# A change to a kernel

A Trainium2 kernel in raw Bass. Each change is traced through the code before it is run; then its result is given, and at the end why.

## The inputs

From the reference program:

~~~python
D_MODEL = 1024
BATCH = 1
SEQ = 256
DEPTH = 2
CHUNK = 64
N_A = DEPTH // 2
N_B = DEPTH - N_A
N_DENSE = (DEPTH + 1) // 2
N_MOE = DEPTH // 2
CONV_WIDTH = 31
HEAD_DIM = 64
N_HEADS = D_MODEL // HEAD_DIM
N_KV_HEADS = 4
GROUP = N_HEADS // N_KV_HEADS
WINDOW_CHUNKS = 2
NUM_BUCKETS = 32
MAX_DISTANCE = 128
D_FF = 2816
N_EXPERTS = 8
TOP_K = 2
D_FF_EXPERT = 3584
EPS = 1e-6
kernel_name = "yoco_conformer_swa_sink_moe"
_drawn_inputs = setup_inputs
def setup_inputs(seed: int = 0) -> dict:
    key = jax.random.key(seed)
    ks = jax.random.split(key, 32)
    f32 = jnp.float32
    def nrm(k, shape, fan_in):
        return jax.random.normal(k, shape, f32) * (fan_in ** -0.5)
    def gain(k, shape):
        return jnp.ones(shape, f32) + 0.01 * jax.random.normal(k, shape, f32)
    def small(k, shape, scale=0.01):
        return scale * jax.random.normal(k, shape, f32)
    D = D_MODEL
    return {
        "x": jax.random.normal(ks[0], (BATCH, SEQ, D), f32),
        "norm_mix_g": gain(ks[1], (DEPTH, D)),
        "norm_ffn_g": gain(ks[2], (DEPTH, D)),
        "conv_pw1_w": nrm(ks[3], (N_A, D, 2 * D), D),
        "conv_pw1_b": small(ks[4], (N_A, 2 * D)),
        "conv_dw_w": nrm(ks[5], (N_A, CONV_WIDTH, D), CONV_WIDTH),
        "conv_dw_b": small(ks[6], (N_A, D)),
        "conv_ln_g": gain(ks[7], (N_A, D)),
        "conv_ln_b": small(ks[8], (N_A, D)),
        "conv_pw2_w": nrm(ks[9], (N_A, D, D), D),
        "conv_pw2_b": small(ks[10], (N_A, D)),
        "kv_norm_g": gain(ks[11], (D,)),
        "w_k": nrm(ks[12], (D, N_KV_HEADS * HEAD_DIM), D),
        "w_v": nrm(ks[13], (D, N_KV_HEADS * HEAD_DIM), D),
        "w_q": nrm(ks[14], (N_B, D, N_HEADS * HEAD_DIM), D),
        "attn_sinks": small(ks[15], (N_B, N_HEADS), 0.5),
        "w_o": nrm(ks[16], (N_B, N_HEADS * HEAD_DIM, D), N_HEADS * HEAD_DIM),
        "rel_bias": small(ks[17], (NUM_BUCKETS, N_HEADS), 0.5),
        "ffd_w_gate": nrm(ks[18], (N_DENSE, D, D_FF), D),
        "ffd_w_up": nrm(ks[19], (N_DENSE, D, D_FF), D),
        "ffd_w_down": nrm(ks[20], (N_DENSE, D_FF, D), D_FF),
        "moe_router_w": nrm(ks[21], (N_MOE, D, N_EXPERTS), D),
        "moe_router_b": small(ks[22], (N_MOE, N_EXPERTS)),
        "moe_w_gate": nrm(ks[23], (N_MOE, N_EXPERTS, D, D_FF_EXPERT), D),
        "moe_w_up": nrm(ks[24], (N_MOE, N_EXPERTS, D, D_FF_EXPERT), D),
        "moe_w_down": nrm(ks[25], (N_MOE, N_EXPERTS, D_FF_EXPERT, D), D_FF_EXPERT),
        "final_norm_g": gain(ks[26], (D,)),
    }
def setup_inputs(seed=0):
    import zlib
    import numpy as np
    out = dict(_drawn_inputs(seed))
    spreads = {}
    factors = {'kv_norm_g': 8.0,
     'attn_sinks': 64.0,
     'final_norm_g': 31.468,
     'conv_ln_b': 2.895,
     'moe_router_b': 8.0}
    for name, (base, spread) in spreads.items():
        noise = np.random.default_rng([zlib.crc32(name.encode()), seed]).standard_normal(out[name].shape)
        drawn = base * np.exp(spread * noise) if base else spread * noise
        out[name] = __import__('jax').numpy.asarray(drawn.astype(out[name].dtype))
    for name, factor in factors.items():
        out[name] = (out[name] * factor).astype(out[name].dtype)
    return out
~~~

## The kernel

This version passes the check below. Parts that the changes do not touch are left out, as marked.

~~~python
import math
from contextlib import ExitStack
import numpy as np
import concourse.bass as bass
from concourse import mybir
P = 128
S = 256
D = 1024
TT = S // P
DC = D // P
HALF = 512
CONV = 31
CHUNK = 64
# ... lines 14 to 21 left out
EB = F_EXP // HALF
# ... lines 23 to 34 left out
U_MOE = U_O + O_UNITS
# ... lines 36 to 60 left out
def expert_units():
# ... lines 62 to 65 left out
    return [(kind, b, part) for kind, b in order for part in range(2)]
# ... lines 67 to 76 left out
def trunk(nc, x, norm_mix_g, norm_ffn_g, conv_pw1_w, conv_pw1_b, conv_dw_w, conv_dw_b, conv_ln_g,
# ... lines 78 to 81 left out
    with ctx:
        def sb(name, shape, dt=F32):
            return ctx.enter_context(nc.sbuf_tensor(name, shape, dt))
        def sem(name):
            return ctx.enter_context(nc.semaphore(name))
# ... lines 87 to 93 left out
        hnl = sb("hnl", [P, TT, D], F32R)
        yh = sb("yh", [P, D], F32R)
        yl = sb("yl", [P, D], F32R)
        pick = sb("pick", [P, TT, P], F32R)
        placeT = sb("placeT", [P, S], F32R)
        gate_slot = sb("gate_slot", [P, 1])
        xg_rows = sb("xg_rows", [P, D])
# ... lines 101 to 104 left out
        gB = sb("gB", [P, D])
        rw = sb("rw", [P, DC, E])
        nsinks = sb("nsinks", [P, HEADS])
        X = sb("X", [P, TT, D])
# ... lines 109 to 118 left out
        rstd = sb("rstd", [P, 5, TT])
        mhalf = sb("mhalf", [P, TT])
        eps = sb("eps", [P, 1])
        warm = sb("warm", [P, 2])
        small = sb("small", [P, 236])
        tab = sb("tab", [P, 64], I32)
        PB = [ctx.enter_context(nc.psum_tensor(f"bank{b}", [P, HALF], F32)) for b in range(8)]
        scratch = nc.dram_tensor("bias_scratch", [HEADS, CHUNK, DELTAS], F32).ap()
        hT = R1[:, :].rearrange("p (k s) -> p k s", k=DC)
        hTh, hTl = (part[:, CHUNK:].rearrange("p (k s) -> p k s", k=DC) for part in (high, low))
# ... lines 129 to 156 left out
        xgh = low[:, CHUNK:CHUNK + D].rearrange("p (k s) -> p k s", k=DC)
        xgl = low[:, CHUNK + D:CHUNK + 2 * D].rearrange("p (k s) -> p k s", k=DC)
        hn = prob[:, :, :, :, :].rearrange("p b t h k -> p b (t h k)")
        hnh = high[:, CHUNK:CHUNK + TT * D].rearrange("p (t d) -> p t d", t=TT)
        hrT = R2[:, 0:2048].rearrange("p (k s) -> p k s", k=DC)
        act = R3[:, 0:512]
        pickg = R3[:, 1280:1536].rearrange("p (t s) -> p t s", t=TT)
        iota = R3[:, 2816:3072]
# ... lines 165 to 171 left out
        logit, best, first, second = by_tile(0), by_tile(16), by_tile(32), by_tile(48)
        bestf, mask, rankm, comb = by_tile(64), by_tile(80), by_tile(96), by_tile(112)
        gap, gexp, g1, g2 = col(128, 2), col(130, 2), col(132, 2), col(134, 2)
# ... lines 175 to 225 left out
        k_evicted = sem("k_evicted")
        v_evicted = sem("v_evicted")
        kv_pads = sem("kv_pads")
        router_in = sem("router_in")
        scores_done = sem("scores_done")
        biased = sem("biased")
        nmax_ready = sem("nmax_ready")
        exp_done = sem("exp_done")
        rden_ready = sem("rden_ready")
        prob_ready = sem("prob_ready")
        pT_done = sem("pT_done")
        pT_act = sem("pT_act")
        pv_done = sem("pv_done")
        o_ready = sem("o_ready")
        hn_ready = sem("hn_ready")
        hnh_ready = sem("hnh_ready")
        hnl_ready = sem("hnl_ready")
        hrT_done = sem("hrT_done")
        hrT_act = sem("hrT_act")
        hrT_dve = sem("hrT_dve")
        logits_done = sem("logits_done")
        dgap = sem("gap_ready")
# ... lines 248 to 253 stand in the diff
        rows_ready = sem("rows_ready")
        gathered = sem("gathered")
        xgh_ready = sem("xgh_ready")
        xgl_ready = sem("xgl_ready")
        gates_ready = sem("gates_ready")
        counts_done = sem("counts_done")
        rwg_ready = sem("rwg_ready")
        nsinks_ready = sem("nsinks_ready")
        bias_cut = sem("bias_cut")
        q_high = sem("q_high")
        q_low = sem("q_low")
        q_ready = sem("q_ready")
        h_high = sem("h_high")
        h_low = sem("h_low")
        facth_ready = sem("facth_ready")
        factl_ready = sem("factl_ready")
        oh_ready = sem("oh_ready")
        wh_ready = sem("wh_ready")
        wl_ready = sem("wl_ready")
        halves_used = sem("halves_used")
        ath_ready = sem("ath_ready")
        place_done = sem("place_done")
# ... lines 276 to 297 left out
        dense_at = {u: U_FFD + n for n, u in enumerate(dense_units())}
        expert_at = {u: U_MOE + n for n, u in enumerate(expert_units())}
# ... lines 300 to 321 left out
        def _(sp):
# ... lines 323 to 332 left out
            for j in range(4):
                load(U_PW1 + 2 * j, pw1[:, :, 256 * j:256 * j + 256], 8)
                load(U_PW1 + 2 * j + 1, pw1[:, :, D + 256 * j:D + 256 * j + 256], 8)
# ... lines 336 to 346 left out
            for n, (kind, i) in enumerate(dense_units()):
# ... lines 348 to 364 left out
            def load_pass(i, e):
                for u, (kind, b, part) in enumerate(expert_units()):
                    n = U_MOE + u
                    split_done(sp, n - RING, 1, i)
                    if kind == "d":
                        dst = slot(n).rearrange("p (k f) -> p k f", k=2)
                        src = md[bass.ds(e, 1), :, 4 * b + 2 * part:4 * b + 2 * part + 2, :]
                    else:
                        dst = slot(n).rearrange("p (k f) -> p k f", k=4)
                        src = (mg if kind == "g" else mu)[bass.ds(e, 1), :, 4 * part:4 * part + 4,
                                                          HALF * b:HALF * (b + 1)]
# ... lines 376 to 387 left out
            for t in range(TT):
                for half in range(2):
                    cols = slice(half * HALF, (half + 1) * HALF)
# ... lines 391 to 394 left out
        def _(pool):
            pool.memset(ident[:, :], 0.0).then_inc(consts, 1)
            pool.memset(ones[:, :], 1.0 / D).then_inc(consts, 1)
            pool.memset(mhalf[:, :], -0.5).then_inc(consts, 1)
            pool.memset(eps[:, :], EPS).then_inc(consts, 1)
# ... lines 400 to 403 left out
            def root(n, t):
                pool.wait_ge(ms_ready, TT * n + t + 1)
                pool.tensor_tensor(rstd[:, n, t:t + 1], ms[:, n, t:t + 1], mhalf[:, t:t + 1],
# ... lines 407 to 425 left out
            pool.iota(iota_i, pattern=[[1, S]], base=0, channel_multiplier=0).then_inc(consts, 1)
# ... lines 427 to 435 left out
                              ap=[[DELTAS - 1, CHUNK], [CHUNK * DELTAS, GROUP], [1, BAND]])
                for r in range(2):
                    for t in range(TT):
                        pool.dma_start(bias[64 * r:64 * r + 64, g % 2, t, :, :], src).then_inc(bias_in[g], 16)
            def cut_bias(g):
                pool.wait_ge(bias_in[g], 64)
                pool.memset(bias[0:64, g % 2, 0, :, 0:CHUNK], -1e30).then_inc(bias_cut, 1)
            load_bias(0)
            load_bias(1)
            cut_bias(0)
            cut_bias(1)
            for g in range(KV_HEADS):
                pool.wait_ge(rden_ready, g + 1)
                for t in range(TT):
                    pool.tensor_tensor(prob[:, g % 2, t], prob[:, g % 2, t],
                                       spread(softm[:, g, 5, t, :].rearrange("p (h a) -> p h a", a=1), 2, BAND),
                                       ALU.mult).then_inc(prob_ready, 1)
                if g < 2:
                    pool.wait_ge(biased, 2 * g + 2)
                    load_bias(g + 2)
                    cut_bias(g + 2)
            for t in range(TT):
# ... lines 458 to 463 stand in the diff
        def _(sa):
            vectors = [(CV_MIX0, norm_mix_g.rearrange("l (k p) -> (l k) p", p=P)),
                       (CV_FFN0, norm_ffn_g.rearrange("l (k p) -> (l k) p", p=P)),
                       (CV_KV, kv_norm_g.rearrange("(k p) -> k p", p=P)),
                       (CV_PW1B, conv_pw1_b.rearrange("l (k p) -> (l k) p", p=P)),
                       (CV_DWB, conv_dw_b.rearrange("l (k p) -> (l k) p", p=P)),
                       (CV_LNG, conv_ln_g.rearrange("l (k p) -> (l k) p", p=P)),
                       (CV_LNB, conv_ln_b.rearrange("l (k p) -> (l k) p", p=P))]
            for r, src in vectors:
                sa.dma_start(cvrows[r:r + src.shape[0], :], src).then_inc(params_in, 16)
            def norm_square(n, t, junk):
                if n == 0:
                    sa.wait_ge(x_in[t], 16)
                else:
                    sa.wait_ge(x_upd, 4 * (n - 1) + 2 * (t + 1))
                sa.activation(junk[:, t * D:(t + 1) * D], X[:, t, :], ACT.Square,
                              accum_out=ss[:, n, t:t + 1]).then_inc(squares, 1)
            def norm_squares(n, junk):
                for t in range(TT):
                    norm_square(n, t, junk)
            def norm_out(n, dst, gain):
                for k in (0, 1, 4, 5):
# ... lines 486 to 490 left out
            tap_list = list(enumerate(matrix_taps()))
# ... lines 492 to 520 left out
            sa.activation(warm[:, 0:1], eps[:, 0:1], ACT.Sqrt).then_inc(tables, 1)
            for t in range(TT):
                for part, (lo, hi) in enumerate(((0, DVE_CHUNKS), (DVE_CHUNKS, DC))):
                    sa.wait_ge(vc_ready, 2 * t + part + 1)
                    sa.activation(tokens(sq[:, lo:hi, :], t), tokens(vA if part == 0 else vB, t),
                                  ACT.Square).then_inc(sq_ready, 1)
            for t in range(TT):
                sa.wait_ge(var_done, t + 1)
                sa.activation(ln_std[:, t * P:(t + 1) * P], PB[3 - t][:, 0:P], ACT.Sqrt,
                              bias=eps[:, 0:1]).then_inc(std_ready, 1)
            sa.activation(warm[:, 1:2], eps[:, 0:1], ACT.Silu).then_inc(tables, 1)
            for t in range(TT):
                for c in range(DC):
                    sa.wait_ge(vn_ready, 2 * t + (1 if c < DVE_CHUNKS else 2))
                    sa.activation(tokens(sq[:, c, :], t), tokens(v_chunk(c), t), ACT.Silu,
# ... lines 536 to 557 left out
            for i in range(FB):
# ... lines 559 to 561 left out
                sa.activation(fsil[:, i % 2, :], PB[4][:, :], ACT.Silu).then_inc(fsil_ready, 1)
# ... lines 563 to 605 left out
            exps(0)
            queries(2)
            high_parts(U_O)
            exps(1)
            queries(3)
            probs_T(0)
            high_parts(U_O + 1)
            probs_T(1)
            exps(2)
            exps(3)
            probs_T(2)
            high_parts(U_O + 2)
            probs_T(3)
            high_parts(U_O + 3)
            high_parts(expert_at["g", 0, 0])
            def router_in_T(t):
                sa.wait_ge(hrT_done, t + 1)
                sa.copy(tokens(hrT[:, 0:4, :], t), PB[4 + 2 * t][:, :].rearrange("p (k s) -> p k s", k=4))\
                    .then_inc(hrT_act, 1)
            def token_high(t):
                sa.wait_ge(hn_ready, t + 1)
                sa.wait_ge(rstd_ready, 3 * TT + t + 1)
# ... lines 628 to 643 stand in the diff
                    sa.wait_ge(gathered, 2 * i + q + 1)
                    sa.copy(xgh[:, 4 * q:4 * q + 4, :], PB[5 + q][:, :].rearrange("p (k s) -> p k s", k=4))\
                        .then_inc(xgh_ready, 1)
            def split_high(i, kind, b):
                for part in range(2):
                    high_parts(expert_at[kind, b, part], i)
            def silu(i, b):
                product_done(sa, expert_at["g", b, 1], i)
                sa.activation(act, PB[0][:, :], ACT.Silu).then_inc(sil_ready, 1)
            def act_high(i, b):
# ... lines 654 to 660 stand in the diff
                act_high(i, 0)
                silu(i, 1)
                split_high(i, "d", 0)
                sa.wait_ge(place_done, i + 1)
                sa.copy(placeT[:, :], PB[7][:, 0:S]).then_inc(place_ready, 1)
                sa.copy(gate_slot[:, :], PB[7][:, S:S + 1]).then_inc(place_ready, 1)
                for b in range(2, EB):
                    split_high(i, "g", b)
                    split_high(i, "u", b)
                    act_high(i, b - 1)
                    silu(i, b)
                    split_high(i, "d", b - 1)
                high_parts(expert_at["d", EB - 1, 0], i)
                act_high(i, EB - 1)
                take_rows(i + 1)
                high_parts(expert_at["d", EB - 1, 1], i)
                take_xg(i + 1)
                if not last:
                    split_high(i + 1, "g", 0)
                product_done(sa, expert_at["d", EB - 1, 1], i)
                sa.wait_ge(place_ready, 2 * i + 2)
# ... lines 682 to 689 stand in the diff
            with sa.Fori(0, final) as i:
                expert_pass(i, False)
            with sa.Fori(final, passes) as i:
                expert_pass(i, True)
            for t in range(TT):
                sa.wait_ge(x_final, t + 1)
                sa.activation(R1[:, t * D:(t + 1) * D], X[:, t, :], ACT.Square,
                              accum_out=ss[:, 4, t:t + 1]).then_inc(squares, 1)
        @block.tensor
        def _(pe):
            used = [0]
            def consume(ins):
                used[0] += 1
                ins.then_inc(units_used, 1)
            def keep_busy(bank, n):
                for _ in range(n):
                    pe.matmul(PB[bank][:, 0:P], ident[:, :], ident[:, :], start=True, stop=True)
            pe.wait_ge(consts, 6)
            keep_busy(1, 17)
            pe.wait_ge(params_in, 16 * 7)
            pe.transpose(PB[0][:, 0:CV_ROWS], cvrows, ident[0:CV_ROWS, 0:CV_ROWS]).then_inc(cv_T, 1)
            def norm_T(n):
# ... lines 712 to 754 left out
            for m, (c, w) in enumerate(matrix_taps()):
# ... lines 756 to 765 left out
            keep_busy(1, 10)
# ... lines 767 to 772 left out
            keep_busy(1, 10)
            for t in range(TT):
                for k in range(DC):
# ... lines 776 to 779 left out
                    for half in range(2):
                        mm = pe.matmul(x_bank(t, half)[:, :], tokens(sq[:, k, :], t),
                                       w[:, k % 2, half * HALF:(half + 1) * HALF], start=(k == 0),
# ... lines 783 to 787 left out
            keep_busy(7, 10)
            def three_passes(out_bank, a, b, start, stop, **kw):
                for n, (lhs, rhs) in enumerate(((a[0], b[0]), (a[1], b[0]), (a[0], b[1]))):
# ... lines 791 to 805 left out
            def row_product(n, banks, act_parts, first, last):
                order = [(h, t) for h in range(2) for t in range(TT)]
                if last:
                    order = [(h, t) for t in range(TT) for h in range(2)]
                for h, t in order:
                    if t == 0:
                        split_done(pe, n, h)
                    for half in range(2):
                        mm = three_passes(banks(t, half)[:, :],
                                          [a[:, h, t * P:(t + 1) * P] for a in act_parts],
                                          parts(n, h, slice(half * HALF, (half + 1) * HALF)),
                                          first and h == 0, last and h == 1)
                    if t == 1:
                        mm.then_inc(halves_used, 1)
                    elif last and h == 1:
# ... lines 821 to 912 left out
            values(1)
            scores(2)
            scores(3)
            out_product(0)
            out_product(1)
            values(2)
            values(3)
            out_product(2)
            out_product(3)
            for t in range(TT):
                pe.wait_ge(x_upd, B_X + 2 * (t + 1))
                for k in range(DC):
                    mm = pe.transpose(PB[4 + 2 * t + k // 4][:, k % 4 * P:(k % 4 + 1) * P], X[:, t, k * P:(k + 1) * P],
                                      ident[:, :])
                mm.then_inc(hrT_done, 1)
                if t == 0:
                    keep_busy(0, 3)
            pe.wait_ge(rwg_ready, 1)
            for t in range(TT):
                pe.wait_ge(hrT_act, t + 1)
                pe.wait_ge(hrT_dve, t + 1)
                for k in range(DC):
# ... lines 935 to 941 stand in the diff
            pe.matmul(PB[2][:, E:2 * E], tri, mask[:, 1, :], start=True, stop=False)
            pe.matmul(PB[2][:, E:2 * E], ones[:, :], mask[:, 0, :], start=False, stop=True).then_inc(rank_done, 1)
            pe.matmul(PB[3][:, 0:E], ones[:, :], mask[:, 0, :], start=True, stop=False)
            pe.matmul(PB[3][:, 0:E], ones[:, :], mask[:, 1, :], start=False, stop=True).then_inc(counts_done, 1)
            keep_busy(7, 4)
            def gather(i):
                pe.wait_ge(slots_ready, i + 1)
                for half in range(2):
                    for t in range(TT):
                        for n, part in enumerate((hnh, hnl)):
                            mm = pe.matmul(PB[5 + half][:, :], pick[:, t, :],
                                           part[:, t, half * HALF:(half + 1) * HALF],
                                           start=(t == 0 and n == 0), stop=(t == 1 and n == 1))
# ... lines 955 to 961 stand in the diff
                    mm.then_inc(gathered, 1)
            def expert_in(i, kind, b):
                bank = PB[0 if kind == "g" else 1]
                if b:
                    pe.wait_ge(sil_ready if kind == "g" else act_ready, i * EB + b)
                for part in range(2):
                    n = expert_at[kind, b, part]
                    if kind == "g" and b == 0:
                        pe.wait_ge(xgl_ready, 2 * i + (part + 1))
                    for h in range(2):
                        split_done(pe, n, h, i)
                        for q in range(2):
                            k = 4 * part + 2 * h + q
                            mm = three_passes(bank[:, :], (xgh[:, k, :], xgl[:, k, :]),
                                              parts(n, h, slice(q * HALF, (q + 1) * HALF)), k == 0, k == DC - 1)
                        mm.then_inc(halves_used, 1)
            def expert_out(i, b, parts_of=range(2)):
                pe.wait_ge(atl_ready, i * EB + (b + 1))
                for part in parts_of:
                    n = expert_at["d", b, part]
                    for h in range(2):
                        split_done(pe, n, h, i)
                        j = 2 * part + h
                        for half in range(2):
                            mm = three_passes(PB[3 + half][:, :], (ath[:, j, :], atl[:, j, :]),
                                              parts(n, h, slice(half * HALF, (half + 1) * HALF)),
# ... lines 988 to 994 left out
            def combine(i, t, banks=(5, 6)):
                for half in range(2):
# ... lines 997 to 1000 left out
                    for n, part in enumerate((yh, yl)):
                        mm = pe.matmul(PB[banks[half]][:, :], placeT[:, t * P:(t + 1) * P],
                                       part[:, half * HALF:(half + 1) * HALF], start=(n == 0), stop=(n == 1))
                    mm.then_inc(o_done, 1)
            def expert_pass(i, last):
                pe.wait_ge(gates_ready, i + 1)
                for t in range(TT):
                    pe.matmul(PB[7][:, S:S + 1], pickg[:, t, :], ones[:, 0:1], start=(t == 0), stop=(t == TT - 1))
                for t in range(TT):
                    mm = pe.transpose(PB[7][:, t * P:(t + 1) * P], pick[:, t, :].bitcast(F32), ident[:, :])
                mm.then_inc(place_done, 1)
                for b in range(1, EB):
                    expert_in(i, "g", b)
                    transpose_act(i, b - 1)
                    expert_in(i, "u", b)
                    expert_out(i, b - 1)
                transpose_act(i, EB - 1)
                gather(i + 1)
                expert_out(i, EB - 1, (0,))
                gather_T(i + 1)
                expert_out(i, EB - 1, (1,))
                if not last:
                    expert_in(i + 1, "g", 0)
                combine(i, 0)
                if not last:
                    expert_in(i + 1, "u", 0)
# ... lines 1027 to 1036 stand in the diff
            passes = pe.value_load(tab[0:1, 32:33], min_val=E, max_val=MAX_PASSES)
            final = pe.value_load(tab[0:1, 33:34], min_val=E - 1, max_val=MAX_PASSES - 1)
            with pe.Fori(0, final) as i:
                expert_pass(i, False)
            with pe.Fori(final, passes) as i:
                expert_pass(i, True)
            assert used[0] == U_FFD
        @block.vector
        def _(ve):
            chain = [0]
            def link(ins):
                chain[0] += 1
                ins.then_inc(dve, 1)
                ve.wait_ge(dve, chain[0])
            def mean_square(n, t):
                ve.wait_ge(squares, TT * n + t + 1)
                ve.tensor_scalar(ms[:, n, t:t + 1], ss[:, n, t:t + 1], 1.0 / D, EPS, ALU.mult, ALU.add)\
                    .then_inc(ms_ready, 1)
            def root_done(n, t):
                ve.wait_ge(rstd_ready, TT * n + t + 1)
            def scale_diag(n, t):
                root_done(n, t)
                ve.tensor_scalar(diag[:, t, :], ident[:, :], rstd[:, n, t:t + 1], None, ALU.mult)\
                    .then_inc(diag_ready, 1)
            def norm_out(n, dst, gain):
                for k in (2, 3, 6, 7):
                    ve.wait_ge(xT_done, 4 * n + k // 2 + 1)
                    ve.tensor_scalar(dst[:, k, :], xT_bank(k), cv[:, gain + k:gain + k + 1], None, ALU.mult)\
                        .then_inc(hT_dve, 1)
            def add_mix(n, t):
# ... lines 1067 to 1070 left out
                for half in range(2):
                    xs = X[:, t, half * HALF:(half + 1) * HALF]
                    ve.tensor_tensor(xs, x_bank(t, half)[:, :], xs, ALU.add).then_inc(x_upd, 1)
            mean_square(0, 0)
            mean_square(0, 1)
# ... lines 1076 to 1089 left out
            for t in range(TT):
                ve.tensor_tensor(X[:, t, :], X[:, t, :], pw2_bias, ALU.add).then_inc(x_biased, 1)
            ve.wait_ge(cv_ready, 2)
            def glu(c):
                ve.wait_ge(sig_ready, c + 1)
                ve.scalar_tensor_tensor(out=upad[:, c, CONV - 1:], in0=PB[c // 2 % 2][:, (c % 2) * S:(c % 2 + 1) * S],
                                        scalar=cv[:, CV_PW1B + c:CV_PW1B + c + 1], in1=sig[:, c % 2, :],
                                        op0=ALU.add, op1=ALU.mult).then_inc(glu_ready, 1)
            def conv_tap(c, w):
                v = v_chunk(c)
                if w == 0:
                    ins = ve.tensor_scalar(v, upad[:, c, 0:S], dw[:, c, 0:1], cv[:, CV_DWB + c:CV_DWB + c + 1],
                                           ALU.mult, ALU.add)
                else:
                    ins = ve.scalar_tensor_tensor(out=v, in0=upad[:, c, w:w + S], scalar=dw[:, c, w:w + 1], in1=v,
                                                  op0=ALU.mult, op1=ALU.add)
                return ins
# ... lines 1107 to 1111 left out
            for m, (c, w) in enumerate(vector_taps()):
# ... lines 1113 to 1120 left out
                ins = conv_tap(c, w)
                if w == CONV - 1:
                    ins.then_inc(v_dve, 1)
                else:
                    ins.then_inc(dve, 1)
# ... lines 1126 to 1134 left out
            for t in range(TT):
                ve.wait_ge(std_ready, t + 1)
                link(ve.reciprocal(tokens(ln_rstd, t), tokens(ln_std, t)))
                r = tokens(ln_rstd, t).rearrange("p (a s) -> p a s", a=1)
                ve.wait_ge(vc_ready, 2 * t + 2)
                ve.tensor_tensor(tokens(vA, t), tokens(vA, t), spread(r, 1, DVE_CHUNKS), ALU.mult)\
                    .then_inc(vn_ready, 1)
                ve.tensor_tensor(tokens(vB, t), tokens(vB, t), spread(r, 1, PE_CHUNKS), ALU.mult)\
                    .then_inc(vn_ready, 1)
            def low_parts(n, later=0):
                for h in range(2):
                    ve.wait_ge(wh_ready, later * PASS_HALVES + (half_no(n, h) + 1))
                    ve.tensor_tensor(wl[:, place(n, h), :], ring_half(n, h), wh[:, place(n, h), :].bitcast(F32),
                                     ALU.subtract).then_inc(wl_ready, 1)
            norm_parts = [0]
            def norm_low(high_part, low_part, gain):
                for k in range(DC):
# ... lines 1152 to 1154 left out
                    ve.scalar_tensor_tensor(out=low_part[:, k, :], in0=xT_bank(k), scalar=cv[:, gain + k:gain + k + 1],
                                            in1=high_part[:, k, :].bitcast(F32), op0=ALU.mult,
                                            op1=ALU.subtract).then_inc(h_low, 1)
            ve.wait_ge(router_in, 32)
            ve.tensor_tensor(rw[:, :, :], rw[:, :, :],
                             spread(cv[:, CV_FFN1:CV_FFN1 + DC].rearrange("p (k a) -> p k a", a=1), 2, E),
                             ALU.mult).then_inc(rwg_ready, 1)
            ve.wait_ge(late_in, 32)
            ve.tensor_scalar(nsinks[:, :], sinks[:, :], -1.0, None, ALU.mult).then_inc(nsinks_ready, 1)
            low_parts(dense_at["g", 0])
            low_parts(dense_at["u", 0])
            ve.wait_ge(x_biased, 2)
            for t in range(TT):
                add_mix(1, t)
                mean_square(1, t)
                scale_diag(1, t)
            norm_low(hTh, hTl, CV_FFN0)
            for i in range(FB):
                if i:
                    low_parts(dense_at["d", i - 1])
                else:
                    low_parts(dense_at["g", 1])
                product_done(ve, dense_at["u", i])
                ve.wait_ge(fsil_ready, i + 1)
                ve.tensor_tensor(fact[:, i % 2].rearrange("p j s -> p (j s)"), PB[5][:, :], fsil[:, i % 2, :],
                                 ALU.mult).then_inc(fact_ready, 1)
                if 0 < i < FB - 1:
                    low_parts(dense_at["g", i + 1])
# ... lines 1183 to 1185 left out
                if i + 1 < FB:
                    low_parts(dense_at["u", i + 1])
            low_parts(dense_at["d", FB - 1])
            low_parts(U_KV)
            for t in range(TT):
                add_mix(2, t)
                mean_square(2, t)
                scale_diag(2, t)
            norm_low(hTh, hTl, CV_KV)
            low_parts(U_KV + 1)
            for k in range(DC):
                if k % 2 == 0:
                    ve.wait_ge(q_high, k + 2)
                ve.scalar_tensor_tensor(out=ql[:, k, :], in0=xT_bank(k), scalar=cv[:, CV_MIX1 + k:CV_MIX1 + k + 1],
                                        in1=qh[:, k, :].bitcast(F32), op0=ALU.mult, op1=ALU.subtract)\
                    .then_inc(q_low, 1)
            low_parts(U_Q)
# ... lines 1203 to 1210 left out
            low_parts(U_Q + 1)
            low_parts(U_Q + 2)
# ... lines 1213 to 1215 left out
            link(ve.tensor_copy(iota, iota_i))
            link(ve.memset(tabf, 0.0))
            link(ve.tensor_copy(tabf[:, 0:E], iota[:, 0:E]))
            link(ve.memset(tabf[:, 16 + E:16 + MAX_PASSES], float(P)))
            def softmax_front(g):
# ... lines 1221 to 1225 left out
                for r in range(2):
                    ve.tensor_tensor(prob[:, g % 2, :, r::2, :],
                                     PB[own_bank(g) + r][:, :].rearrange("p (t h k) -> p t h k", t=TT, h=2),
                                     bias[:, g % 2, :, r::2, :], ALU.add).then_inc(biased, 1)
                ve.wait_ge(biased, 2 * g + 2)
                link(ve.tensor_reduce(softm[:, g, 0], prob[:, g % 2], AX.X, ALU.max))
                nsk = spread(nsinks[:, GROUP * g:GROUP * g + GROUP].rearrange("p (a h) -> p a h", a=1), 1, TT)
                sk = spread(sinks[:, GROUP * g:GROUP * g + GROUP].rearrange("p (a h) -> p a h", a=1), 1, TT)
                ve.scalar_tensor_tensor(out=softm[:, g, 1], in0=softm[:, g, 0], scalar=-1.0, in1=nsk, op0=ALU.mult,
                                        op1=ALU.min).then_inc(nmax_ready, 1)
                ve.wait_ge(nmax_ready, 2 * g + 1)
                ve.tensor_tensor(softm[:, g, 2], softm[:, g, 1], sk, ALU.add).then_inc(nmax_ready, 1)
            def softmax_sum(g):
                ve.wait_ge(exp_done, g + 1)
                link(ve.tensor_tensor(softm[:, g, 3], softm[:, g, 3], softm[:, g, 4], ALU.add))
                ve.reciprocal(softm[:, g, 5], softm[:, g, 3]).then_inc(rden_ready, 1)
            def heads_out(g):
                ve.wait_ge(pv_done, g + 1)
                o = PB[own_bank(g)][:, :].rearrange("p (t j q) -> p t j q", t=TT, j=2)
                hi = hTh[:, 2 * g:2 * g + 2, :].rearrange("p j (t q) -> p t j q", t=TT)
                lo = hTl[:, 2 * g:2 * g + 2, :].rearrange("p j (t q) -> p t j q", t=TT)
                ve.tensor_copy(hi, o).then_inc(oh_ready, 1)
                ve.wait_ge(oh_ready, g + 1)
                ve.tensor_tensor(lo, o, hi.bitcast(F32), ALU.subtract).then_inc(o_ready, 1)
            softmax_front(0)
            low_parts(U_Q + 3)
            softmax_sum(0)
            softmax_front(1)
            low_parts(U_O)
            softmax_sum(1)
            heads_out(0)
            heads_out(1)
            low_parts(U_O + 1)
            softmax_front(2)
            softmax_front(3)
            softmax_sum(2)
            softmax_sum(3)
            heads_out(2)
            low_parts(U_O + 2)
            heads_out(3)
            low_parts(U_O + 3)
            low_parts(expert_at["g", 0, 0])
            add_mix(3, 0)
            mean_square(3, 0)
            add_mix(3, 1)
            def router_in_T(t):
# ... lines 1272 to 1281 stand in the diff
                ve.wait_ge(logits_done, t + 1)
                link(ve.scalar_tensor_tensor(out=logit[:, t, :], in0=PB[t][:, 0:E], scalar=rstd[:, 3, t:t + 1],
                                             in1=rb[:, :], op0=ALU.mult, op1=ALU.add))
                link(ve.max(best[:, t, :], logit[:, t, :]))
                link(ve.max_index(best_i[:, t, :], best[:, t, :], logit[:, t, :]))
                link(ve.tensor_copy(bestf[:, t, :], best_i[:, t, :]))
# ... lines 1288 to 1302 stand in the diff
                                         scalar=1.0, in1=mask, op0=ALU.add, op1=ALU.mult))
            link(ve.tensor_scalar(rankm, rankm, -1.0, None, ALU.add))
# ... lines 1305 to 1325 stand in the diff
                                           ALU.is_equal)
                ins.then_inc(slots_ready, 1)
                for t in range(TT):
                    ins = ve.tensor_scalar(pickg[:, t, :], iota[:, bass.ds(r0, P)], rankm[:, t, bass.ds(e, 1)],
                                           comb[:, t, bass.ds(e, 1)], ALU.is_equal, ALU.mult)
                ins.then_inc(gates_ready, 1)
            def slots(i):
                e = ve.value_load(tab[0:1, bass.ds(i, 1)], min_val=0, max_val=E - 1)
                r0 = ve.value_load(tab[0:1, bass.ds(i + 16, 1)], min_val=0, max_val=P)
                pick_slots(e, r0)
            def take_xg(i):
                for q in range(2):
                    ve.wait_ge(xgh_ready, 2 * i + q + 1)
                    ve.tensor_tensor(xgl[:, 4 * q:4 * q + 4, :], PB[5 + q][:, :].rearrange("p (k s) -> p k s", k=4),
                                     xgh[:, 4 * q:4 * q + 4, :].bitcast(F32), ALU.subtract).then_inc(xgl_ready, 1)
# ... lines 1341 to 1346 stand in the diff
            for j in range(MAX_PASSES - E):
                link(ve.scalar_tensor_tensor(out=best[:, 0, :], in0=cum, scalar=float(j + 1), in1=wide,
                                             op0=ALU.is_equal, op1=ALU.mult, accum_out=tabf[:, E + j:E + j + 1]))
# ... lines 1350 to 1359 stand in the diff
            passes = ve.value_load(tab[0:1, 32:33], min_val=E, max_val=MAX_PASSES)
            def act_low(i, b):
                ve.wait_ge(ath_ready, i * EB + (b + 1))
                ve.tensor_tensor(atl[:, :, :], PB[2][:, :].rearrange("p (j s) -> p j s", j=4),
                                 ath[:, :, :].bitcast(F32), ALU.subtract).then_inc(atl_ready, 1)
            def gate_up(i, b):
                ve.wait_ge(sil_ready, i * EB + (b + 1))
                product_done(ve, expert_at["u", b, 1], i)
                ve.tensor_tensor(act, PB[1][:, :], act, ALU.mult).then_inc(act_ready, 1)
            def add_share(i, t, banks=(5, 6)):
                for half in range(2):
                    ve.wait_ge(o_done, i * 4 + (2 * t + half + 1))
                    xs = X[:, t, half * HALF:(half + 1) * HALF]
                    ve.tensor_tensor(xs, PB[banks[half]][:, :], xs, ALU.add).then_inc(o_added, 1)
            def expert_pass(i, last):
                gate_up(i, 0)
                split_low(i, "u", 1)
                act_low(i, 0)
                split_low(i, "d", 0)
                gate_up(i, 1)
                for b in range(2, EB):
                    split_low(i, "g", b)
# ... lines 1382 to 1388 left out
                low_parts(expert_at["d", EB - 1, 0], i)
                act_low(i, EB - 1)
                low_parts(expert_at["d", EB - 1, 1], i)
                take_xg(i + 1)
                if not last:
                    split_low(i + 1, "g", 0)
                for half in range(2):
                    cols = slice(half * HALF, (half + 1) * HALF)
                    ve.wait_ge(y_high, 2 * i + (half + 1))
                    ve.scalar_tensor_tensor(out=yl[:, cols], in0=PB[3 + half][:, :], scalar=gate_slot[:, 0:1],
                                            in1=yh[:, cols].bitcast(F32), op0=ALU.mult,
                                            op1=ALU.subtract).then_inc(y_low, 1)
                if not last:
                    split_low(i + 1, "u", 0)
                add_share(i, 0)
                if last:
# ... lines 1405 to 1417 left out
            def final_scale(t, half):
                cols = slice(half * HALF, (half + 1) * HALF)
                root_done(4, t)
                ve.scalar_tensor_tensor(out=X[:, t, cols], in0=X[:, t, cols], scalar=rstd[:, 4, t:t + 1],
                                        in1=gF[:, cols], op0=ALU.mult, op1=ALU.mult).then_inc(final_ready, 1)
            ve.wait_ge(gf_in, 16)
            mean_square(4, 0)
            final_scale(0, 0)
            mean_square(4, 1)
# ... lines 1427 to 1433 left out
    half, exact = BUCKETS // 2, BUCKETS // 4
# ... lines 1435 to 1444 left out
def kernel(**inputs):
# ... lines 1446 to 1452 left out
    out = nc.dram_tensor("out", (1, S, D), F32, kind="ExternalOutput").ap()
# ... lines 1454 to 1456 left out
~~~

## The check

Each version is built for the chip and then run in the instruction-level simulator with its race detector on. The run must end, and the outputs must be finite and agree with the reference within bounds. A version can fail by a data race, a semaphore race, a deadlock, NaN or inf, wrong values, a read of memory that it has not written, or a refusal by the build. The simulator fills memory that was never written with NaN and refuses most reads of bytes that still belong to an earlier tile. The race detector takes semaphore waits and drains, with what follows from them, as order. Queue order serves between TensorE's matmuls and transposes, except in the row-tile case below; on another engine it does not order a compute instruction's write after an earlier compute instruction's read, whatever the distance. It also counts as data races, when nothing orders them, two engines on one PSUM bank and 32-partition quadrant, reads included; two matmuls from different row tiles of one tiling mode into one bank and quadrant; and two Pool instructions in which different Q7 cores both read or both write the same 16 partitions, the cores being counted from each operand's start partition. A wait on an engine's compute instruction covers its earlier compute instructions. Most reads of SBUF or PSUM bytes last written under another tensor's name are refused, padding included.

## Change 1, to the kernel above

~~~diff
--- before.py
+++ after.py
@@ -248,6 +248,8 @@
         egap = sem("gap_exp")
         mask_ready = sem("mask_ready")
         rank_done = sem("rank_done")
+        gate_step = sem("gate_step")
+        gains_ready = sem("gains_ready")
         table_ready = sem("table_ready")
         slots_ready = sem("slots_ready")
         rows_done = sem("rows_done")
@@ -458,6 +460,20 @@
                 pool.wait_ge(x_upd, B_X + 2 * (t + 1))
                 pool.tensor_tensor(hn[:, t, :], X[:, t, :], gB[:, :], ALU.mult).then_inc(hn_ready, 1)
                 root(3, t)
+            pool.wait_ge(gains_ready, 1)
+            pool.wait_ge(slots_ready, 1)
+            def step(ins, n):
+                ins.then_inc(gate_step, 1)
+                pool.wait_ge(gate_step, n)
+            for t in range(TT):
+                pool.tensor_scalar(first[:, t, :], first[:, t, :], g1[:, t:t + 1], None, ALU.mult)
+                ins = pool.tensor_scalar(second[:, t, :], second[:, t, :], g2[:, t:t + 1], None, ALU.mult)
+            step(ins, 1)
+            step(pool.tensor_tensor(comb, first, second, ALU.add), 2)
+            for t in range(TT):
+                ins = pool.tensor_scalar(pickg[:, t, :], iota[:, 0:P], rankm[:, t, 0:1], comb[:, t, 0:1],
+                                         ALU.is_equal, ALU.mult)
+            ins.then_inc(gates_ready, 1)
             for t in range(TT):
                 root(4, t)
         @block.scalar
@@ -628,16 +644,16 @@
                 sa.mul(hnh[:, t, :], hn[:, t, :], rstd[:, 3, t:t + 1]).then_inc(hnh_ready, 1)
             norm_square(3, 0, R1)
             router_in_T(0)
+            token_high(0)
+            router_in_T(1)
             norm_square(3, 1, R1)
-            router_in_T(1)
-            token_high(0)
+            token_high(1)
             high_parts(expert_at["g", 0, 1])
-            token_high(1)
             sa.wait_ge(dgap, 1)
             sa.activation(gexp, gap, ACT.Exp).then_inc(egap, 1)
             def take_rows(i):
                 for half in range(2):
-                    sa.wait_ge(rows_done, 2 * i + half + 1)
+                    sa.wait_ge(rows_done, 2 * (i - 1) + half + 1)
                     sa.copy(xg_rows[:, half * HALF:(half + 1) * HALF], PB[5 + half][:, :]).then_inc(rows_ready, 1)
             def take_xg(i):
                 for q in range(2):
@@ -654,7 +670,6 @@
                 sa.wait_ge(actT_done, i * EB + (b + 1))
                 sa.copy(ath[:, :, :], PB[2][:, :].rearrange("p (j s) -> p j s", j=4)).then_inc(ath_ready, 1)
             def expert_pass(i, last):
-                split_high(i, "u", 0)
                 silu(i, 0)
                 split_high(i, "g", 1)
                 split_high(i, "u", 1)
@@ -682,8 +697,10 @@
                 for half in range(2):
                     sa.mul(yh[:, half * HALF:(half + 1) * HALF], PB[3 + half][:, :], gate_slot[:, 0:1])\
                         .then_inc(y_high, 1)
-            take_rows(0)
+                if not last:
+                    split_high(i + 1, "u", 0)
             take_xg(0)
+            split_high(0, "u", 0)
             sa.wait_ge(table_ready, 1)
             passes = sa.value_load(tab[0:1, 32:33], min_val=E, max_val=MAX_PASSES)
             final = sa.value_load(tab[0:1, 33:34], min_val=E - 1, max_val=MAX_PASSES - 1)
@@ -935,7 +952,7 @@
                     mm = pe.matmul(PB[t][:, 0:E], hrT[:, k, t * P:(t + 1) * P], rw[:, k, :],
                                    start=(k == 0), stop=(k == DC - 1))
                 mm.then_inc(logits_done, 1)
-            keep_busy(3, 11)
+            keep_busy(3, 5)
             pe.wait_ge(mask_ready, 1)
             pe.wait_ge(consts, 10)
             pe.matmul(PB[2][:, 0:E], tri, mask[:, 0, :], start=True, stop=True)
@@ -955,7 +972,7 @@
                     mm.then_inc(rows_done, 1)
             def gather_T(i):
                 for q in range(2):
-                    pe.wait_ge(rows_ready, 2 * i + q + 1)
+                    pe.wait_ge(rows_ready, 2 * (i - 1) + q + 1)
                     for k in range(4):
                         ch = (4 * q + k) * P
                         mm = pe.transpose(PB[5 + q][:, k * P:(k + 1) * P], xg_rows[:, ch:ch + P], ident[:, :])
@@ -1027,10 +1044,17 @@
                     combine(i, 1)
                 else:
                     combine(i, 1, (0, 1))
+            pe.wait_ge(slots_ready, 1)
             pe.wait_ge(hnh_ready, TT)
-            pe.wait_ge(hnl_ready, TT)
-            gather(0)
-            gather_T(0)
+            for q in range(2):
+                pe.wait_ge(hnl_ready, TT + q)
+                for k in range(4):
+                    ch = (4 * q + k) * P
+                    for n, part in enumerate((hnh, hnl)):
+                        for t in range(TT):
+                            mm = pe.matmul(PB[5 + q][:, k * P:(k + 1) * P], part[:, t, ch:ch + P], pick[:, t, :],
+                                           start=(n == 0 and t == 0), stop=(n == 1 and t == 1))
+                mm.then_inc(gathered, 1)
             expert_in(0, "g", 0)
             expert_in(0, "u", 0)
             pe.wait_ge(table_ready, 1)
@@ -1272,10 +1296,10 @@
                 ve.wait_ge(hrT_done, t + 1)
                 ve.tensor_copy(tokens(hrT[:, 4:8, :], t), PB[5 + 2 * t][:, :].rearrange("p (k s) -> p k s", k=4))\
                     .then_inc(hrT_dve, 1)
-            def token_low(t):
+            def token_low(t, lo=0, hi=D):
                 ve.wait_ge(hnh_ready, t + 1)
-                ve.scalar_tensor_tensor(out=hnl[:, t, :], in0=hn[:, t, :], scalar=rstd[:, 3, t:t + 1],
-                                        in1=hnh[:, t, :].bitcast(F32), op0=ALU.mult,
+                ve.scalar_tensor_tensor(out=hnl[:, t, lo:hi], in0=hn[:, t, lo:hi], scalar=rstd[:, 3, t:t + 1],
+                                        in1=hnh[:, t, lo:hi].bitcast(F32), op0=ALU.mult,
                                         op1=ALU.subtract).then_inc(hnl_ready, 1)
             def choose(t):
                 root_done(3, t)
@@ -1288,15 +1312,15 @@
                 link(ve.tensor_scalar(first[:, t, :], iota[:, 0:E], bestf[:, t, 0:1], None, ALU.is_equal))
                 link(ve.tensor_scalar(second[:, t, :], iota[:, 0:E], bestf[:, t, 1:2], None, ALU.is_equal))
             router_in_T(0)
-            mean_square(3, 1)
             router_in_T(1)
             token_low(0)
+            mean_square(3, 1)
             choose(0)
             choose(1)
             ve.tensor_tensor(mask, first, second, ALU.add).then_inc(mask_ready, 1)
             ve.tensor_tensor(gap.rearrange("p (t a) -> p t a", a=1), best[:, :, 1:2], best[:, :, 0:1], ALU.subtract)\
                 .then_inc(dgap, 1)
-            token_low(1)
+            token_low(1, 0, HALF)
             ve.wait_ge(mask_ready, 1)
             ve.wait_ge(rank_done, 1)
             link(ve.scalar_tensor_tensor(out=rankm, in0=PB[2][:, 0:2 * E].rearrange("p (t e) -> p t e", t=TT),
@@ -1305,21 +1329,12 @@
             for t in range(TT):
                 ins = ve.tensor_scalar(pick[:, t, :], iota[:, 0:P], rankm[:, t, 0:1], None, ALU.is_equal)
             ins.then_inc(slots_ready, 1)
+            token_low(1, HALF, D)
+            ve.wait_ge(egap, 1)
+            link(ve.tensor_scalar(g2, gexp, 1.0, None, ALU.add))
+            link(ve.reciprocal(g1, g2))
+            ve.tensor_tensor(g2, gexp, g1, ALU.mult).then_inc(gains_ready, 1)
             ve.wait_ge(counts_done, 1)
-            ve.wait_ge(dgap, 1)
-            def first_gates():
-                ve.wait_ge(egap, 1)
-                link(ve.tensor_scalar(g2, gexp, 1.0, None, ALU.add))
-                link(ve.reciprocal(g1, g2))
-                link(ve.tensor_tensor(g2, gexp, g1, ALU.mult))
-                for t in range(TT):
-                    link(ve.tensor_scalar(first[:, t, :], first[:, t, :], g1[:, t:t + 1], None, ALU.mult))
-                    link(ve.scalar_tensor_tensor(out=comb[:, t, :], in0=second[:, t, :], scalar=g2[:, t:t + 1],
-                                                 in1=first[:, t, :], op0=ALU.mult, op1=ALU.add))
-                for t in range(TT):
-                    ins = ve.tensor_scalar(pickg[:, t, :], iota[:, 0:P], rankm[:, t, 0:1], comb[:, t, 0:1],
-                                           ALU.is_equal, ALU.mult)
-                ins.then_inc(gates_ready, 1)
             def pick_slots(e, r0):
                 for t in range(TT):
                     ins = ve.tensor_scalar(pick[:, t, :], iota[:, bass.ds(r0, P)], rankm[:, t, bass.ds(e, 1)], None,
@@ -1341,6 +1356,8 @@
             def split_low(i, kind, b):
                 for part in range(2):
                     low_parts(expert_at[kind, b, part], i)
+            take_xg(0)
+            low_parts(expert_at["g", 0, 1])
             link(ve.tensor_scalar(over, PB[3][:, 0:E], float(P), None, ALU.is_gt))
             link(ve.tensor_tensor_scan(cum, ones[:, 0:E], over, 0.0, ALU.mult, ALU.add))
             link(ve.tensor_tensor(wide, over, iota[:, 0:E], ALU.mult))
@@ -1350,10 +1367,7 @@
             link(ve.tensor_scalar(tabf[:, 32:33], cum[:, E - 1:E], float(E), None, ALU.add))
             link(ve.tensor_scalar(tabf[:, 33:34], cum[:, E - 1:E], float(E - 1), None, ALU.add))
             ve.tensor_copy(tab[:, 0:36], tabf).then_inc(table_ready, 1)
-            take_xg(0)
-            low_parts(expert_at["g", 0, 1])
             low_parts(expert_at["u", 0, 0])
-            first_gates()
             low_parts(expert_at["u", 0, 1])
             split_low(0, "g", 1)
             ve.wait_ge(table_ready, 1)
~~~

### Trace

1. Hunks in order.
- Semaphores: `gate_step` and `gains_ready` are added.
- Pool: the first gates (`first`, `second`, `comb`, `pickg`) are computed here, with `gates_ready` incremented.
- ACT: `token_high(0)`, `router_in_T(1)`, `norm_square(3, 1)` and `token_high(1)` are reordered. `take_rows` waits on `rows_done` at `2 * (i - 1)`.
- ACT: `split_high(i, "u", 0)` moves from the start of a pass to the end of the previous one, or to before the `table_ready` wait for pass 0. `take_rows(0)` goes.
- PE: `keep_busy(3, 11)` becomes 5, and `gather_T` waits on `rows_ready` at `2 * (i - 1)`. The first gather writes the transposed rows straight into PB[5] and PB[6].
- DVE: `token_low` takes columns, `mean_square(3, 1)` moves later, gains come early, `first_gates` and the `dgap` wait go, and `take_xg(0)` with `low_parts` g01 precedes the table.

2. ACT order: can `token_high(0)` overwrite bytes still read? `hnh[:, 0, :]` is `high[:, CHUNK:CHUNK+1024]`, the bytes of hTh chunks 0 to 3, which the output products read. ACT has already passed `sa.wait_ge(hrT_done, 1)` in `router_in_T(0)`. That increment is on a PE transpose issued after all four `out_product` calls, and matmuls complete in program order. So no read of hTh is outstanding.

3. Can that order lock up?
- ACT `token_high(0)` needs `hn_ready` 1 and `rstd_ready` 7. Pool `root(3, 0)` needs `ms_ready` 7, from DVE `mean_square(3, 0)`, which needs `squares` 7, from ACT `norm_square(3, 0)`, already issued.
- DVE then runs add_mix(3, 1), both router copies (`hrT_done` 1 and 2, from PE) and `token_low(0)` (`hnh_ready` 1). Next is `mean_square(3, 1)` (`squares` 8), which ACT reaches after `router_in_T(1)` with no DVE dependence beyond `x_upd`.
- `token_high(1)` needs `rstd_ready` 8, from Pool root(3, 1), from that mean square.

The chain runs forward.

4. `hnl_ready` counts: token_low(0) gives 1, `token_low(1, 0, HALF)` gives 2 and `token_low(1, HALF, D)` gives 3. PE waits `TT + q`: 2 before columns 0 to 511, 3 before 512 to 1023. For q=0, ch runs 0, 128, 256, 384; for q=1, 512 to 896. Each read lies in written columns. `rstd[:, 3, t]` and `hn` reach DVE through `hnh_ready`, which ACT raises after waiting on both.

5. Does the direct gather compute the same thing? `out = lhsT.T @ rhs`, with lhsT `part[:, t, ch:ch+P]` as [token, feature] and rhs `pick[:, t, :]` as [token, slot], gives [feature, slot]. That is the layout the old transpose left in `PB[5+q][:, k*P:(k+1)*P]`. Both operands are F32R. In each k group, start is only at n=0, t=0 and stop at n=1, t=1. A later k's start clears the whole bank's written bits, but the Trainium skill's PSUM page says data is kept, and the earlier k group has by then finished. Four closed groups in one bank are therefore right.

6. Banks 5 and 6 before that gather: the router transposes put data there, read by DVE (5) and ACT (6). PE passed `hrT_act` 2 and `hrT_dve` 2 before the logits. Afterwards `gathered` becomes 1 and 2, which are `2*0+q+1`. While PE fills PB[6], ACT copies PB[5]: different banks. DVE reads each only after `xgh_ready`.

7. Row counters. The first `gather` is now `gather(1)`: `rows_done` 1 and 2, and ACT `take_rows(1)` waits `2*0+half+1`, 1 and 2. `gather_T(1)` waits `rows_ready` 1 and 2, then raises `gathered` to 3 and 4; `take_xg(1)` waits `2*1+q+1`, 3 and 4. At i+1=5 the row waits are 9 and 10, after four earlier pairs. `slots_ready` still counts from 1 at the first pick, and `gather(1)` waits 2.

8. PE now waits `slots_ready` 1, `hnh_ready` 2 and `hnl_ready` 2, 3. All come from DVE before its `egap` wait, and ACT's `Exp` needs only `dgap`. ACT `take_xg(0)` then meets `gathered`, DVE `take_xg(0)` follows, `low_parts` g01 needs `wh_ready` that ACT raised before the exp, and the table follows. ACT's early `split_high(0, "u", 0)` can wait only on weights or on PE using earlier halves. PE's `expert_in(0, "g", 0)` needs xgl and g halves, all from DVE work before the table. Even if the unprinted loader waits on `table_ready`, DVE reaches it without u from ACT. No cycle.

9. `split_high` u at the pass end: ACT's order remains ..., yh mul, u of i+1, silu of i+1, as it was across the loop edge. The last pass has `if not last`, and its u was split by the pass before or the prologue. With final passes at E-1 or more, each u is split exactly once.

10. Pool gates.
- Inputs: g1 and g2 are covered by `gains_ready`; `rankm` was linked before; `iota` earlier still.
- DVE read `first` and `second` for `mask` and waited `mask_ready`, so Pool's overwrite is ordered.
- `step(ins, 1)` waits on the last of four tensor_scalars, which covers the earlier three; the sum waits 2; `pickg` follows. All operands start at partition 0, so each core keeps its own partitions. Nothing is in PSUM, so Pool may touch it.

11. Who else uses these bytes? `pickg` in R3 is read by PE after `gates_ready`. Older R3 users on PE and ACT precede the logits and `egap`, which DVE waited on. DVE next reads `comb` and writes `pickg` in `slots(1)`, whose wait is among lines left out. It has to guard `pick` against PE's transposes, and those follow PE's `gates_ready` wait, so such a wait would also order Pool's writes. The same order keeps DVE's later `gates_ready` increments behind Pool's first.

12. Removed waits. `ve.wait_ge(dgap, 1)` ordered gap's read of `best` before the scan loop's write of `best[:, 0, :]`. `ve.wait_ge(egap, 1)` remains, and ACT raises egap only after `sa.wait_ge(dgap, 1)`; order survives by that route. `first_gates`' egap wait moved with the gains.

13. PB[3] counts are now read after `take_xg(0)`. PE's next write there is `expert_out`, past `pe.wait_ge(table_ready, 1)`; the expert inputs use banks 0 and 1. Do `over`, `cum` or `wide` share columns with live g1 and g2? Their definitions are left out; columns 136 to 235 of `small` are free of the printed ones, so no overlap shows.

14. Forecast: no fault is found. The riskiest access is Pool writing `comb` and `pickg` against DVE's later use, ordered through `pe.wait_ge(gates_ready, i + 1)` ahead of `place_done`. The unprinted guard in `slots` and the unprinted columns leave some doubt. The version should pass.

Verdict before the run: it passes the check (chance of passing: 82 in 100).

### Result

The version passed the check. It also gave the right result on a Trainium2 chip.

## Why change 1 passed

A near version deadlocked:

~~~text
DeadlockException: Deadlock detected!
simulate(): machine quiescent with 54 timeline(s) still parked — deadlock:
  core 0 I-1606: parked on SemWait { wait: SyncWait { sync_type: semaphore, id: 185, ant_name: Some("table_ready"), wait_mode: sem_ge_imm, wait_value: Some(1), wait_reg: None }, receive_overhead_ns: 4 }
  core 0 I-180: parked on SemWait { wait: SyncWait { sync_type: semaphore, id: 206, ant_name: Some("wl_ready"), wait_mode: sem_ge_imm, wait_value: Some(92), wait_reg: None }, receive_overhead_ns: 0 }
[cut]
~~~

From that version to this one:

~~~diff
--- before.py
+++ after.py
@@ -671,6 +671,4 @@
                 sa.copy(ath[:, :, :], PB[2][:, :].rearrange("p (j s) -> p j s", j=4)).then_inc(ath_ready, 1)
             def expert_pass(i, last):
-                sa.activation(warm[:, 1:2], eps[:, 0:1], ACT.Silu)
-                split_high(i, "u", 0)
                 silu(i, 0)
                 split_high(i, "g", 1)
@@ -700,5 +698,8 @@
                     sa.mul(yh[:, half * HALF:(half + 1) * HALF], PB[3 + half][:, :], gate_slot[:, 0:1])\
                         .then_inc(y_high, 1)
+                if not last:
+                    split_high(i + 1, "u", 0)
             take_xg(0)
+            split_high(0, "u", 0)
             sa.wait_ge(table_ready, 1)
             passes = sa.value_load(tab[0:1, 32:33], min_val=E, max_val=MAX_PASSES)
@@ -1358,5 +1359,4 @@
             take_xg(0)
             low_parts(expert_at["g", 0, 1])
-            low_parts(expert_at["u", 0, 0])
             link(ve.tensor_scalar(over, PB[3][:, 0:E], float(P), None, ALU.is_gt))
             link(ve.tensor_tensor_scan(cum, ones[:, 0:E], over, 0.0, ALU.mult, ALU.add))
@@ -1368,4 +1368,5 @@
             link(ve.tensor_scalar(tabf[:, 33:34], cum[:, E - 1:E], float(E - 1), None, ALU.add))
             ve.tensor_copy(tab[:, 0:36], tabf).then_inc(table_ready, 1)
+            low_parts(expert_at["u", 0, 0])
             low_parts(expert_at["u", 0, 1])
             split_low(0, "g", 1)
~~~

The easiest place to break was the preparation of `u` halves around the table. ACT parks at `sa.wait_ge(table_ready, 1)`, and DVE's `low_parts` must first pass `ve.wait_ge(wh_ready, ...)`, raised by ACT's `high_parts`. So DVE must not need a `u` high half before it writes the table while ACT makes that half only after it.

The near version did exactly that. Its `low_parts(expert_at["u", 0, 0])` stood before the table's instructions, and `split_high(i, "u", 0)` stood inside `expert_pass`, behind ACT's wait. The message shows one timeline on `table_ready` 1, which is never raised, and one on `wl_ready` 92, a low half never made. The engines are not named: likely ACT or another table reader, and PE or the weight loader, which both call `split_done`. DVE's stop on `wh_ready` is not in the shown part.

This version breaks the circle on both sides. `split_high(0, "u", 0)` precedes ACT's wait, and `ve.tensor_copy(tab[:, 0:36], tabf).then_inc(table_ready, 1)` precedes `low_parts(expert_at["u", 0, 0])`. DVE reaches the table with only `g` halves, whose high parts ACT issued before `sa.wait_ge(dgap, 1)`. Either side alone would break this circle by the code. The rule is the code's: a wait cannot be met by an increment queued behind itself.

The trace in hindsight. Step 8 decided it: "DVE reaches it without u from ACT" is the order that the near version lacked. Step 9 holds as well: with `final` at least 7, the prologue and the pass ends split each pass's first `u` once.

Step 8 has one false phrase, "All come from DVE before its `egap` wait": of the three semaphores named, `hnh_ready` comes from ACT's `sa.mul` in `token_high`, still ahead of the `Exp`, so no cycle follows.

Steps 11 and 13 rested on left-out lines: the call and wait around `slots`, the earlier users of R3, and the columns of `over`, `cum` and `wide`. The simulator's pass settles these for the check, and the correct chip run shows no harm there.

To carry over. When work that one engine hands to another is moved around a semaphore that the first engine also waits on, list what the second engine needs before it raises that semaphore. Each such item must be issued by the first engine ahead of its wait.
